# A change to a kernel

A Trainium2 kernel in Tile. Each change is traced through the code before it is run; then its result is given, and at the end why.

## The inputs

From the reference program:

~~~python
D_MODEL = 1024
BATCH = 1
SEQ = 256
DEPTH = 2
HEAD_DIM = 64
A_HEADS = 4
A_KEY_DIM = 64
A_VAL_DIM = 64
A_CHUNK = 16
B_CHANNELS = 256
B_KERNEL = 31
C_HEADS = 4
C_PATTERNS = ((128, 1), (512, 4), (2048, 16))
C_BLOCK = 64
D_HEADS = 4
D_KV_HEADS = 2
D_HALF_WINDOW = 128
ROPE_THETA = 500000.0
ROPE_DIM = HEAD_DIM // 4
FFN_DIM = 2816
N_EXPERTS = 8
TOP_K = 2
EXPERT_DIM = 3584
MOE_BLOCK = 128
A_WIDTH = A_HEADS * A_VAL_DIM
B_WIDTH = B_CHANNELS
C_WIDTH = C_HEADS * HEAD_DIM
D_WIDTH = D_HEADS * HEAD_DIM
MIX_WIDTH = A_WIDTH + B_WIDTH + C_WIDTH + D_WIDTH
IN_SIZES = (A_HEADS * A_KEY_DIM, A_HEADS * A_KEY_DIM, A_HEADS * A_KEY_DIM, A_WIDTH, A_WIDTH,
            B_CHANNELS, B_CHANNELS,
            C_WIDTH, C_WIDTH, C_WIDTH,
            D_WIDTH, D_KV_HEADS * HEAD_DIM, D_KV_HEADS * HEAD_DIM)
IN_WIDTH = sum(IN_SIZES)
DEEPNORM_ALPHA = (2 * DEPTH) ** 0.25
DEEPNORM_BETA = (8 * DEPTH) ** -0.25
LN_EPS = 1e-5
RMS_EPS = 1e-6
NEG_INF = -1e30
def setup_inputs(seed: int = 0) -> dict:
    key = jax.random.key(seed)
    ks = jax.random.split(key, 24)
    nrm = lambda k, shape, scale: jax.random.normal(k, shape, jnp.float32) * scale
    n_dense = (DEPTH + 1) // 2
    n_moe = DEPTH // 2
    return {
        "x": nrm(ks[0], (BATCH, SEQ, D_MODEL), 1.0),
        "c": nrm(ks[1], (BATCH, D_MODEL), 1.0),
        "positions": jnp.broadcast_to(jnp.arange(SEQ, dtype=jnp.int32), (BATCH, SEQ)),
        "w_ada": nrm(ks[2], (DEPTH, D_MODEL, 6 * D_MODEL), 0.1 * D_MODEL ** -0.5),
        "b_ada": nrm(ks[3], (DEPTH, 6 * D_MODEL), 0.01),
        "w_in": nrm(ks[4], (DEPTH, D_MODEL, IN_WIDTH), D_MODEL ** -0.5),
        "w_out": nrm(ks[5], (DEPTH, MIX_WIDTH, D_MODEL), DEEPNORM_BETA * MIX_WIDTH ** -0.5),
        "a_lower_bound": nrm(ks[6], (DEPTH, A_HEADS * A_KEY_DIM), 0.5),
        "a_norm_w": 1.0 + nrm(ks[7], (DEPTH, A_VAL_DIM), 0.02),
        "b_conv_w": nrm(ks[8], (DEPTH, B_KERNEL, B_CHANNELS), B_KERNEL ** -0.5),
        "b_conv_b": nrm(ks[9], (DEPTH, B_CHANNELS), 0.02),
        "b_norm_w": 1.0 + nrm(ks[10], (DEPTH, B_CHANNELS), 0.02),
        "b_norm_b": nrm(ks[11], (DEPTH, B_CHANNELS), 0.02),
        "d_sink": nrm(ks[12], (DEPTH, D_HEADS), 1.0),
        "ln_w": 1.0 + nrm(ks[13], (DEPTH, 2, D_MODEL), 0.02),
        "ln_b": nrm(ks[14], (DEPTH, 2, D_MODEL), 0.02),
        "ffn_w_up": nrm(ks[15], (n_dense, D_MODEL, 2 * FFN_DIM), D_MODEL ** -0.5),
        "ffn_w_down": nrm(ks[16], (n_dense, FFN_DIM, D_MODEL), DEEPNORM_BETA * FFN_DIM ** -0.5),
        "moe_router": nrm(ks[17], (n_moe, D_MODEL, N_EXPERTS), D_MODEL ** -0.5),
        "moe_w_up": nrm(ks[18], (n_moe, N_EXPERTS, D_MODEL, 2 * EXPERT_DIM), D_MODEL ** -0.5),
        "moe_w_down": nrm(ks[19], (n_moe, N_EXPERTS, EXPERT_DIM, D_MODEL), DEEPNORM_BETA * EXPERT_DIM ** -0.5),
    }
def setup_inputs(seed=0):
    import zlib
    import numpy as np
    out = dict(_drawn_inputs(seed))
    spreads = {}
    factors = {'b_ada': 3.317,
     'a_lower_bound': 4.691,
     'a_norm_w': 23.037,
     'b_conv_b': 4.759,
     'b_norm_w': 23.973,
     'b_norm_b': 8.0,
     'd_sink': 70.593}
    for name, (base, spread) in spreads.items():
        noise = np.random.default_rng([zlib.crc32(name.encode()), seed]).standard_normal(out[name].shape)
        drawn = base * np.exp(spread * noise) if base else spread * noise
        out[name] = __import__('jax').numpy.asarray(drawn.astype(out[name].dtype))
    for name, factor in factors.items():
        out[name] = (out[name] * factor).astype(out[name].dtype)
    return out
~~~

## The kernel

This version passes the check below. Parts that the changes do not touch are left out, as marked.

~~~python
import math
from contextlib import ExitStack
import numpy as np
import concourse.bass as bass
from concourse import mybir
F32 = mybir.dt.float32
F32R = mybir.dt.float32r
I32 = mybir.dt.int32
U32 = mybir.dt.uint32
U8 = mybir.dt.uint8
AF = mybir.ActivationFunctionType
ALU = mybir.AluOpType
AX = mybir.AxisListType
P = 128
S = 256
NB = S // P
D = 1024
KD = D // P
# ... lines 19 to 21 left out
CONV = 31
# ... lines 23 to 27 left out
NE = 8
EDIM = 3584
FB = 256
NFB = FFN // FB
NEB = EDIM // FB
# ... lines 33 to 36 left out
RING = 10
RAW = 4
KS = ((4, 5, 0, 1, 6, 7, 2, 3), (4, 5, 2, 3, 0, 1, 6, 7))
TAIL = 4
AHEAD = 1
HOLD = 3
PAIRS = 6
# ... lines 44 to 52 left out
MANY = (0, 1, 2)
FEW = (3, 4, 5, 6, 7)
ROWS = (P, P + QD, P, HD, QD, QD, QD, QD)
OVER = 1
LEAD = 4
LAST = 5
# ... lines 59 to 69 left out
        same = (s // (2 * h)) == (u // (2 * h))
# ... lines 71 to 90 left out
def lay_out(i):
# ... lines 92 to 99 left out
    aq, aff, afb, ai, ag, bv, bg, cq, ck, cv = [cols[256 * j:256 * j + 256] for j in range(10)]
# ... lines 101 to 103 left out
    order = np.concatenate([z, aq, ai, cq, ck, dq, dk, dv, cv, ag, bv, bg])
# ... lines 105 to 116 left out
    def up(w, nb):
        lead = w.shape[:-2]
        w = w.reshape(*lead, 2, 4, P, 2, nb, FB)
        k = len(lead)
        return w.transpose(*range(k), k + 4, k, k + 2, k + 1, k + 3, k + 5)
# ... lines 122 to 128 left out
OUTS = {"out": ((S, D), F32)}
def trunk(tc, a, dbg=None):
    nc = tc.nc
    ctx = ExitStack()
    V, A, T, G = nc.vector, nc.scalar, nc.tensor, nc.gpsimd
    const = ctx.enter_context(tc.tile_pool(name="const", bufs=1))
    base = ctx.enter_context(tc.tile_pool(name="base", bufs=1))
    sml = ctx.enter_context(tc.tile_pool(name="sml", bufs=2))
    psm = ctx.enter_context(tc.tile_pool(name="psm", bufs=1, space=bass.MemoryType.PSUM))
    psa = ctx.enter_context(tc.tile_pool(name="psa", bufs=2, space=bass.MemoryType.PSUM))
    def show(name, ap):
        if dbg is not None and name in dbg:
            nc.gpsimd.dma_start(a[name], ap)
    def bank(tag):
        return psm.tile([P, 512], F32, name=tag, bufs=count[tag])
    def acc2():
        return [psa.tile([P, 512], F32, name=f"acc{j}") for j in range(2)]
    mix = ExitStack()
    work = mix.enter_context(tc.tile_pool(name="mix", bufs=1))
    count = {"pa": 2, "pb": 1, "pc": 1, "wp": 4, "hT": 4, "qS": 2, "FL": 2, "qk": 2, "qT": 2, "att": 2, "attT": 2,
             "aff": 2}
    def s4(name, tag, dt=F32):
        return work.tile([P, 1024], dt, name=name, tag=tag, bufs=count.get(tag, 1))
    def s2(name, tag):
        return work.tile([P, 512], F32, name=name, tag=tag, bufs=count.get(tag, 1))
    def s1(name, dt=F32):
        return base.tile([P, 256], dt, name=name, tag="k1", bufs=8)
    lo_, hi_ = slice(0, HD), slice(HD, P)
    sc = work.tile([P, D], F32, name="sc")
    nc.scalar.dma_start(sc, a["c"].to_broadcast([P, D]))
# ... lines 159 to 161 left out
    slots, inv = small[:, 3 * P:4 * P], small[:, 4 * P:4 * P + HR]
    slots2, slots4 = small[:, PACKED:PACKED + P], small[:, PACKED + P:PACKED + 2 * P]
    turns, prior, limits = [small[:, PLACES + NE * j:PLACES + NE * j + NE] for j in range(3)]
    bac = const.tile([P, DEPTH, 6, KD], F32, name="bac")
    nc.scalar.dma_start(bac, a["b_ada_c"])
    x = const.tile([P, NB, D], F32, name="x")
    nc.scalar.dma_start(x, a["x"].rearrange("(b p) d -> p b d", p=P))
    lnc = const.tile([P, DEPTH, 2, 2, KD], F32, name="lnc")
    lbr = work.tile([P, DEPTH, NH], F32, name="lbr")
    mraw = s4("mraw", "FL")[:, 0:(len(LEVELS) + 1) * P].rearrange("p (m t) -> p m t", t=P)
    conv = work.tile([P, DEPTH, 2, CONV + 3], F32, name="conv")
    anw = work.tile([P, DEPTH, HD], F32, name="anw")
    pos = work.tile([P, NB], I32, name="pos")
    bias = work.tile([P, 2, NB, S], F32, name="bias")
    sink = const.tile([P, DEPTH * NH], F32, name="sink")
    rtr = const.tile([P, KD, NE], F32, name="rtr")
# ... lines 178 to 184 left out
    def raw(name):
        return base.tile([P, 2048], F32, name=name, tag="raw", bufs=RAW)
    def split_w(src, name):
        return halves(load_w(src, name), name)
    def load_w(src, name):
        w = raw(name)
# ... lines 191 to 209 stand in the diff
        T.matmul(ps, xl, wh, start=False, stop=last)
    def split(h, lo, src):
        A.copy(h, src)
        return V.tensor_sub(lo, src, h.bitcast(F32))
    def rsqrt(v, eps, n):
        tile_ = lambda nm: s1(nm) if n == S else sml.tile([P, n], F32, name=nm, tag=f"{nm}{n}")
        ve, y, q = tile_("rs_v"), tile_("rs_y"), tile_("rs_q")
        V.tensor_scalar(ve, v, eps, None, op0=ALU.add)
        V.tensor_scalar(y.bitcast(U32), ve.bitcast(U32), 1, None, op0=ALU.logical_shift_right)
        V.tensor_scalar(y.bitcast(I32), y.bitcast(I32), -1.0, float(0x5F3759DF), op0=ALU.mult, op1=ALU.add)
# ... lines 220 to 227 left out
        for _ in range(3):
            V.tensor_mul(q, y, y)
            V.tensor_mul(q, q, ve)
            V.tensor_scalar(q, q, -0.5, 1.5, op0=ALU.mult, op1=ALU.add)
# ... lines 232 to 235 left out
    def affine(name, ps, q, cw, cb, n=P, act=False, into=None):
        t = s2(name, "aff") if into is None else into
        for j in range(4):
            k = 4 * q + j
            sl = slice(j * n, (j + 1) * n)
            if j % 2 or act:
                A.activation(t[:, sl], ps[:, sl], AF.Identity, scale=cw[:, k:k + 1], bias=cb[:, k:k + 1])
            else:
                V.tensor_scalar(t[:, sl], ps[:, sl], cw[:, k:k + 1], cb[:, k:k + 1], op0=ALU.mult, op1=ALU.add)
        return t
    def transposed(src, b, q):
        ps = bank("pa")
# ... lines 248 to 251 left out
    def to_T(src, b, q, hT, cw, cb, act=False):
        t = affine("hTf", transposed(src, b, q), q, cw, cb, act=act)
        h, lo = [u[:, :, b * P:(b + 1) * P] for u in hT[q]]
        return split(h, lo, t.rearrange("p (j t) -> p j t", j=4))
    A.activation(sc, sc, AF.Silu)
    mods = {}
    def ada_steps(todo):
        for l, piece, k in todo:
            if k == 0:
                mods[l, piece] = const.tile([P, KD], F32, name=f"mod{l}{piece}")
# ... lines 262 to 264 left out
            for i in range(2):
                wi = w[:, D * i:D * i + D]
                V.tensor_tensor_reduce(wi, wi, sc, 1.0, 0.0, ALU.mult, ALU.add, c[:, i:i + 1])
            V.scalar_tensor_tensor(c, c, float(piece in (1, 2, 4, 5)), bac[:, l, piece, k:k + 2], op0=ALU.add, op1=ALU.add)
            yield
    ada = ada_steps([(0, p, k) for k in range(0, KD, 2) for p in (1, 0)]
                    + [(*lp, k) for lp in ((0, 2), (0, 4), (0, 3), (0, 5), (1, 1), (1, 0), (1, 2), (1, 4), (1, 3), (1, 5))
                       for k in range(0, KD, 2)])
    def feed(n):
        for _ in range(n):
            next(ada, None)
    def gate_rows(l, piece, c):
        last = (l, piece) == (DEPTH - 1, 5)
        r = (base if last else work).tile([P, D], F32, name=f"gate{l}{piece}", tag="glast" if last else "gate", bufs=1)
        for h in range(2):
            diag = s2("gdiag", "aff")
            V.tensor_mul(diag.rearrange("p (k t) -> p k t", k=4), ident[:, None, :].to_broadcast([P, 4, P]),
                         c[:, 4 * h:4 * h + 4, None].to_broadcast([P, 4, P]))
            ps = bank("pc")
            T.matmul(ps, ones, diag, start=True, stop=True)
            A.copy(r[:, 512 * h:512 * h + 512], ps)
        return r
    def ln_cols(l, j, sc1, sh):
        cw, cb = [const.tile([P, KD], F32, name=f"{n}{l}{j}") for n in ("cw", "cb")]
# ... lines 289 to 292 left out
    def residual(b, y, g1):
        t = s4("ln_t", "qk")
        st = sml.tile([P, 2, 6], F32, name="bn_st")
        for q in range(2):
            n = slice(512 * q, 512 * q + 512)
            V.tensor_mul(t[:, n], y[q], g1[:, n])
            V.scalar_tensor_tensor(x[:, b, n], x[:, b, n], ALPHA, t[:, n], op0=ALU.mult, op1=ALU.add)
# ... lines 300 to 302 left out
        return mv, rsqrt(mv[:, 1:2], LN_EPS, 1)
    def normalise(b, mv, r):
        xh = s4("ln_xh", "qT")
        return xh, V.tensor_scalar(xh, x[:, b], mv[:, 0:1], r, op0=ALU.subtract, op1=ALU.mult)
    def norm_affine(l, j, xn, scale=1.0):
        for q in range(2):
# ... lines 309 to 315 stand in the diff
                wb.append(t)
            for b in range(NB):
                G.tensor_mul(x[:, b, n], xn[b][:, n], wb[0])
                G.tensor_add(x[:, b, n], x[:, b, n], wb[1])
    cos = work.tile([P, NB, HR], F32, name="cos")
    sin = work.tile([P, NB, HR], F32, name="sin")
    def rotary_tables():
# ... lines 323 to 335 left out
        for c in (c1, c2, c3):
            V.scalar_tensor_tensor(an, n_f, -c, an, op0=ALU.mult, op1=ALU.add)
        lim = 3.1415925
        V.tensor_scalar(an, an, lim, -lim, op0=ALU.min, op1=ALU.max)
        A.activation(sin, an, AF.Sin)
        A.activation(an, an, AF.Abs)
        V.tensor_scalar(an, an, -1.0, math.pi / 2, op0=ALU.mult, op1=ALU.add)
        A.activation(cos, an, AF.Sin)
    lbt = const.tile([P, NH], F32, name="lbt")
    direction = const.tile([P, 2], F32, name="direction")
    for j, rows in enumerate((lo_, hi_)):
# ... lines 347 to 349 left out
    def lower_bounds():
# ... lines 351 to 355 left out
        A.activation(e, e, AF.Exp)
# ... lines 357 to 362 left out
        V.tensor_scalar(omlb, lbt, -1.0, 1.0, op0=ALU.mult, op1=ALU.add)
    masks = work.tile([P, len(LEVELS) + 1, P], U8, name="masks")
    cu = work.tile([P, S + 2 * PAD], F32, name="cu")
    cup = work.tile([P, 2, S + 2 * PAD], F32R, name="cup")
    for e in (0, PAD + S):
        V.memset(cu[:, e:e + PAD], 0.0)
        for i in range(2):
            A.activation(cup[:, i, e:e + PAD], ident[:, 0:PAD], AF.Copy, scale=0.0)
    def mixer(l, hT, meanwhile):
        def weights(chunk):
            for q in range(2):
                w = early if (l, chunk, q) == (0, 0, 0) else load_w(a["w_in"][l, chunk, q], "win")
                for j, w in enumerate(halves(w, "win")):
                    for i in range(2):
                        yield 4 * q + 2 * j + i, [t[:, 512 * i:512 * i + 512] for t in w]
            feed(PROJ[l])
        def tokens(chunk, out):
            ac = acc2()
# ... lines 381 to 387 left out
        def channels(chunk):
            ac = [acc2() for _ in range(2)]
# ... lines 390 to 441 left out
        for what in ORDER[l]:
# ... lines 443 to 452 left out
        for what in "abc":
# ... lines 454 to 456 left out
    def project_out(l, yT):
# ... lines 458 to 461 left out
        def step(k, b, w, hs=range(2)):
            wh, wl = w
# ... lines 464 to 467 left out
        ws = {}
# ... lines 469 to 479 left out
    def group_a_gates(l, pz):
        F, U = s4("gF", "FL"), s4("gU", "U")
# ... lines 482 to 518 left out
        ps = [products(b, U, W) for b in range(NB)]
# ... lines 520 to 566 left out
    def group_b(l, yh, yl):
        y = s2("cy", "cy").rearrange("p (j t) -> p j t", j=2)
        wj = lambda t: conv[:, l, 0, t:t + 1]
        wp = work.tile([P, 2, CONV], F32R, name="conv_w")
        split(wp[:, 0], wp[:, 1], conv[:, l, 1, 0:CONV])
        ps = bank("pc")[:, 0:S]
# ... lines 573 to 586 left out
        ps = bank("pa").rearrange("p (b n) -> p b n", b=NB)
# ... lines 588 to 598 left out
        ps = bank("pa").rearrange("p (j t) -> p j t", j=2)
# ... lines 600 to 605 left out
    def group_cd(l, qk, vc, put):
# ... lines 607 to 630 left out
        for h in range(NH):
            heads.append((0, h // 2, 2 + h // 2, (lo_, hi_)[h % 2], lambda sb, h=h: vc[:, sb, h * HD:(h + 1) * HD]))
        for h in range(NH):
            kv = h // 2
            heads.append((1, h % 2, 2, (lo_, hi_)[kv],
                          lambda sb, kv=kv: qk[1][:, sb, 384 + kv * HD:384 + (kv + 1) * HD]))
        for g in range(2):
            y = s2("ycd", "ycd").rearrange("p (b n) -> p b n", b=NB)
            for b in range(NB):
                ls = sml.tile([P, NH], F32, name="ls")
                pairs = (((0, 2), (1, 3)), ((0, 1), (2, 3)))[g]
                ac = acc2()
                pT = []
                for i, pair in enumerate(pairs):
                    hs = slice(pair[0], pair[1] + 1, pair[1] - pair[0])
                    ps = ac[i].rearrange("p (h t) -> p h t", h=2)
                    for j, h in enumerate(pair):
                        ti, qc, kc, rows, _ = heads[4 * g + h]
                        T.matmul(ps[:, j], qv[ti][rows, qc, b * P:(b + 1) * P], qv[ti][rows, kc, :], start=True, stop=True)
                    s = s2("att", "att").rearrange("p (h t) -> p h t", h=2)
                    mx, nm = [sml.tile([P, 2], F32, name=n) for n in ("mx", "nm")]
                    for j in range(2):
                        V.tensor_tensor_reduce(s[:, j], ps[:, j], bias[:, g, b], 0.125, -3e38, ALU.add, ALU.max, mx[:, j:j + 1])
# ... lines 654 to 657 left out
                    for j, h in enumerate(pair):
                        A.activation(s[:, j], s[:, j], AF.Exp, bias=nm[:, j:j + 1], accum_out=ls[:, h:h + 1])
                    if g == 1:
                        es = sml.tile([P, 2], F32, name="es")
                        V.tensor_add(es, sk, nm)
                        A.activation(es, es, AF.Exp)
                        V.tensor_add(ls[:, hs], ls[:, hs], es)
                    pt = bank("pb")
# ... lines 666 to 668 left out
                    pT.append(s2("attT", "attT"))
                    A.copy(pT[i], pt)
                    yield
                po = bank("pb")
                for i, pair in enumerate(pairs):
                    for j, h in enumerate(pair):
# ... lines 675 to 682 left out
    def glu_up(ws, *rows):
        ps = [bank("pa") for _ in rows]
        for i, w in enumerate(ws):
            for k in (2 * i, 2 * i + 1):
                wh, wl = [t[:, 512 * (k % 2):512 * (k % 2) + 512] for t in w]
                for p, x_ in zip(ps, rows):
                    mm3(p, *x_(k), wh, wl, k == 0, k == KD - 1)
        return [glu_finish(glu_gate(p)) for p in ps]
    def glu_gate(p):
        g = s1("g_act")
# ... lines 693 to 705 stand in the diff
            T.transpose(ps2[:, j * P:(j + 1) * P], g[:, j * P:(j + 1) * P], ident)
        gh, gl = [s1(n, F32R).rearrange("p (j t) -> p j t", j=2) for n in ("g_h", "g_l")]
        split(gh, gl, ps2[:, 0:FB].rearrange("p (j t) -> p j t", j=2))
        return gh, gl
    def glu_down(ac, g, wd, first, last):
        gh, gl = g
        for h in range(2):
            n = slice(512 * h, 512 * h + 512)
            for j in range(2):
                wh, wl = wd[j]
                mm3(ac[h], gh[:, j], gl[:, j], wh[:, n], wl[:, n], first and j == 0, last and j == 1)
    def up_weights(src):
        for q in range(2):
            yield from split_w(src[q], "wup")
    def ffn(hT):
        accs = [acc2() for _ in range(NB)]
        rows = [lambda k, tb=slice(b * P, (b + 1) * P): [t[:, k % 4, tb] for t in hT[k // 4]] for b in range(NB)]
        def downs(f, gs):
            wd = split_w(a["f_dn"][f], "fdn")
            for b in range(NB):
                glu_down(accs[b], gs[b], wd, f == 0, f == NFB - 1)
        prev = None
        for f in range(NFB):
            gs = glu_up(up_weights(a["f_up"][f]), *rows)
            if prev is not None:
                downs(f - 1, prev)
            prev = gs
            feed(FEED[f])
            if f == 5:
# ... lines 735 to 746 stand in the diff
        many, few = blocks_of(*MANY), blocks_of(*FEW)
        rest, end = many[LEAD:], (len(few) - LAST) / len(few)
# ... lines 749 to 759 stand in the diff
        nc.sync.dma_start(ring[n % RING], a["m_up"][e, f, i] if i < 2 else a["m_dn"][e, f])
    def start_fetching():
        for i in range(RING):
            ring.append(raw("ring") if i < RAW else work.tile([P, 2048], F32, name="rawb", bufs=RING - RAW))
            fetch(i)
    def moe(xn, cw, cb, g2):
        lg = sml.tile([P, NB, NE], F32, name="lg")
        of = const.tile([P, 4 * NB, NE], F32, name="of")
        ind, gate, rank = [of[:, NB * j:NB * j + NB] for j in range(3)]
        V.tensor_copy(of[:, 4 * NB - 1], slots[:, 0:NE])
        tops = []
        for b in range(NB):
            hf = [affine("hTr", transposed(xn[b], b, q), q, cw, cb) for q in range(2)]
            ps = bank("pc")
            for k in range(KD):
                T.matmul(ps[:, 0:NE], hf[k // 4][:, (k % 4) * P:(k % 4 + 1) * P], rtr[:, k], start=k == 0, stop=k == KD - 1)
            V.tensor_copy(lg[:, b], ps[:, 0:NE])
# ... lines 777 to 782 left out
            o2 = sml.tile([P, 2, NE], F32, name="oh2")
            for j in range(2):
                V.tensor_scalar(o2[:, j], slots[:, 0:NE], tf[:, j:j + 1], None, op0=ALU.is_equal)
            V.tensor_add(ind[:, b], o2[:, 0], o2[:, 1])
            tops.append((top, o2))
        show("d_lg", lg)
        ps = bank("pc")
        T.matmul(ps[:, 0:NE], tri, ind[:, 0], start=True, stop=True)
# ... lines 791 to 794 left out
        V.tensor_copy(of[:, 2 * NB:3 * NB + 1], ps[:, 0:24].rearrange("p (b e) -> p b e", e=NE))
        cnt = const.tile([P, 3, NE], I32, name="cnt")
        def gates():
            for b, (top, o2) in enumerate(tops):
# ... lines 799 to 801 left out
                A.activation(d, d, AF.Sigmoid)
# ... lines 803 to 805 left out
        pairs.extend(work.tile([P, 2, 1024], F32R, name=f"pair{i}") for i in range(PAIRS))
        accs = [t for _ in range(2) for t in acc2()]
        def columns(t, n, at=0):
            return t[:, at:at + KD * n * 2].rearrange("p (k t j) -> p k t j", k=KD, j=2)
        xes = [columns(work.tile([P, KD * P * 2], F32R, name=f"xe{i}"), P) for i in range(2)]
        xls = [work.tile([P, KD * HD], F32, name=f"xl{i}") for i in range(2)]
        xov = work.tile([P, KD * QD], F32, name="xov")
        pTs, pTl = [[work.tile([P, NB, P], F32, name=f"{n}{i}") for i in range(2)] for n in ("pT", "pTl")]
        pTo = work.tile([P, NB, P], F32, name="pTo")
        inT = const.tile([P, 5 * NB, NE], F32, name="inT")
        def take_turns():
            key = sml.tile([P, NE], F32, name="key")
            V.scalar_tensor_tensor(key, of[:, 3 * NB], float(NE), prior, op0=ALU.mult, op1=ALU.add)
            big = s1("big").rearrange("p (m e) -> p m e", e=NE)
            V.tensor_tensor(big[:, 0:NE], key[:, None, :].to_broadcast([P, NE, NE]), key[:, :, None].to_broadcast([P, NE, NE]), op=ALU.is_gt)
            place_ = sml.tile([P, NE], F32, name="place")
            V.tensor_reduce(place_, big[:, 0:NE], axis=AX.X, op=ALU.add)
            one = s1("one")[:, 0:NE * NE].rearrange("p (m e) -> p m e", e=NE)
            V.tensor_tensor(one, turns[:, :, None].to_broadcast([P, NE, NE]), place_[:, None, :].to_broadcast([P, NE, NE]), op=ALU.is_equal)
            for h in range(2):
                o = of[:, 4 * h:4 * h + 4]
                big = s1("big").rearrange("p (j m e) -> p j m e", j=4, e=NE)
                V.tensor_mul(big, o[:, :, None, :].to_broadcast([P, 4, NE, NE]), one[:, None].to_broadcast([P, 4, NE, NE]))
                V.tensor_reduce(inT[:, 4 * h:4 * h + 4], big, axis=AX.X, op=ALU.add)
            V.tensor_scalar(inT[:, 4 * NB:5 * NB], inT[:, 2 * NB:3 * NB], float(-P), None, op0=ALU.add)
            V.tensor_copy(cnt[:, 1:3], inT[:, 3 * NB:3 * NB + 2])
            fit = sml.tile([P, NE], F32, name="fit")
            V.tensor_tensor(fit, inT[:, 3 * NB], limits, op=ALU.is_le)
            V.tensor_reduce(place_[:, 0:1], fit, axis=AX.X, op=ALU.min)
            V.tensor_copy(cnt[:, 0, 0:1], place_[:, 0:1])
            who.extend(nc.values_load(cnt[0:1, 2, q:q + 1], engines=[mybir.EngineType.SP], min_val=0, max_val=NE - 1) for q in range(NE))
        def of_turn(q, r):
            t = inT if q or r else of
# ... lines 839 to 845 stand in the diff
            for h in range(2):
                ps = bank(tag)
                for k in range(4):
                    kk = 4 * h + k
                    for b in range(NB):
                        T.matmul(ps[:, k * n:(k + 1) * n], xn[b][:, kk * P:(kk + 1) * P], sel[:, b, 0:n], start=b == 0, stop=b == NB - 1)
                yield from LAG
                t = affine("xef", ps, h, cw, cb, n, into=None if xr is None else xr[:, 4 * h:4 * h + 4].rearrange("p k t -> p (k t)"))
                if xe is not None:
                    split(*[xe[:, 4 * h:4 * h + 4, :, j] for j in range(2)], t[:, 0:4 * n].rearrange("p (k t) -> p k t", k=4))
# ... lines 856 to 862 stand in the diff
            ps = bank("pc").rearrange("p (k t) -> p k t", k=4)
            for b in range(NB):
                T.transpose(ps[:, b], wgt[:, b], ident)
            yield from LAG
            V.tensor_copy(pT, ps[:, 0:NB])
# ... lines 868 to 874 stand in the diff
            return ys
        def scatter(n, ys, pT):
            for h in range(2):
                c, p = slice(512 * h, 512 * h + 512), lies(n, h)
                for b in range(NB):
                    ps = bank("pc")
# ... lines 881 to 896 stand in the diff
            pf = bank("pb")[:, 0:4 * n]
            for c in range(4 // m):
                T.transpose(pf[:, c * P:(c + 1) * P], s[:, c * P:(c + 1) * P], ident)
            pf = pf.rearrange("p (u j t) -> p u j t", u=2, j=2) if n == QD else pf.rearrange("p (j u t) -> p u j t", u=2, j=2)
            g = s1("pk_g")[:, 0:2 * n].rearrange("p (j t) -> p j t", j=2)
            A.activation(g, pf[:, 0], AF.Silu)
            V.tensor_mul(g, g, pf[:, 1])
            return g
        def tiled_down(n, ac, g, wd, first, last):
            if n == QD:
                for h in range(2):
                    for j in range(2):
                        i = 2 * h + j
                        T.matmul(ac[n * i:n * i + n], g[:, j], wd[:, D * j + 512 * h:D * j + 512 * h + 512], start=first, stop=last)
            else:
                for j in range(2):
# ... lines 913 to 962 stand in the diff
                while queue and next(queue[0], queue) is queue:
                    queue.pop(0)
        def drain():
            while queue:
                tick()
        def small_place(t, n):
            return t[:, 0:KD * n].rearrange("p (k t) -> p k t", k=KD)
        def place_of(q):
            if q in MANY:
                i = MANY.index(q) % 2
                return P, xes[i], pTs[i]
            i = FEW.index(q) % 2
            return ROWS[q], small_place(xls[i], ROWS[q]), pTl[i]
        def prepare(q, r, n, to, pT):
# ... lines 977 to 983 stand in the diff
                parts[q] = [(n, to, accs[0:2] if n == P else accs[2:3])]
            parts[OVER].append((QD, small_place(xov, QD), accs[3:4]))
            def prepare_turn(q):
                coming[q] = prepare(q, 0, *place_of(q))
                queue.append(coming[q])
# ... lines 989 to 1010 stand in the diff
                nc.sync.dma_start(ln[:, r], a["ln"][1, 1, r:r + 1, :].to_broadcast([P, D]))
            mv = sml.tile([P, NB, 2], F32, name="bn_mv2")
            for b in range(NB):
                st = sml.tile([P, 2, 6], F32, name="bn_st")
                for h in range(2):
                    c = slice(512 * h, 512 * h + 512)
                    if n:
                        p = lies(n, h)
                        ps = bank("pa")
                        T.matmul(ps, pT[p, b], ys[h][p], start=True, stop=True)
                        V.tensor_add(x[:, b, c], x[:, b, c], ps)
                    V.bn_stats(st[:, h], x[:, b, c])
                V.bn_aggr(mv[:, b], st)
            r = rsqrt(mv[:, :, 1], LN_EPS, NB)
            for b in range(NB):
                for h in range(2):
                    c = slice(512 * h, 512 * h + 512)
                    V.scalar_tensor_tensor(x[:, b, c], x[:, b, c], mv[:, b, 0:1], ln[:, 0, c], op0=ALU.subtract, op1=ALU.mult)
                    V.scalar_tensor_tensor(x[:, b, c], x[:, b, c], r[:, b:b + 1], ln[:, 1, c], op0=ALU.mult, op1=ALU.add)
                    (nc.sync if h else nc.scalar).dma_start(a["out"][b * P:(b + 1) * P, c], x[:, b, c])
        def alone(q, *ns):
            parts = []
            for r, n in enumerate(ns):
                to = xes[r] if n == P else small_place(xls[r], n)
# ... lines 1035 to 1041 stand in the diff
        def any_turn(q, n, kinds=((P, P), (P, HD), (P,), (HD,))):
            most = S if not q else min(S, 2 * S // q)
            if len(kinds) == 1:
                alone(q, *kinds[0])
                return
            over_ = sum(kinds[1])
# ... lines 1048 to 1054 left out
        def one_after_the_other():
            kept, plan[:] = plan[:], one_by_one()
            for q in range(NE):
                any_turn(q, nc.values_load(cnt[0:1, 1, q:q + 1], min_val=0, max_val=S))
            finish()
            plan[:] = kept
        for _ in rows(0, 0, P, xes[0], None, "pa"):
            pass
# ... lines 1063 to 1073 stand in the diff
    src = [x[:, b] for b in range(NB)]
    for l in range(DEPTH):
        hT = halves_T(f"hT{l}")
        last = {}
        for q in range(2):
            if l == 0:
# ... lines 1080 to 1085 left out
        if l > 0:
            held.extend([done] + [last[0, 1]] * HOLD)
# ... lines 1088 to 1098 left out
        ys = accs
        xn = []
        if l == 0:
            hT = halves_T("hTf")
            for b in range(NB):
                t, done = normalise(b, *residual(b, ys[b], g1))
                xn.append(t)
                last = [to_T(t, b, q, hT, cw, cb) for q in range(2)]
            held.extend([done] + [last[0]] * HOLD)
        else:
            st = [residual(b, ys[b], g1) for b in range(NB)]
            mix.close()
            work = ctx.enter_context(tc.tile_pool(name="moe", bufs=1))
            count = {"pa": 2, "pb": 1, "pc": 1, "qk": 1, "qT": 2, "aff": 2}
            start_fetching()
            xn, done = zip(*[normalise(b, *st[b]) for b in range(NB)])
            held.extend([done[-1]] * (2 * AHEAD))
        norm_affine(l, 0, xn, ALPHA if l == DEPTH - 1 else 1.0)
        show(f"d_x{l}", x)
        if l == 0:
# ... lines 1119 to 1121 left out
            src, done = zip(*[normalise(b, *residual(b, accs[b], g2)) for b in range(NB)])
            done = done[-1]
# ... lines 1124 to 1128 left out
def kernel(**inputs):
    import concourse.bacc as bacc
    import concourse.tile as tile
    from concourse.bass_utils import run_bass_kernel_spmd
# ... lines 1133 to 1135 left out
    for k, (shape, dt) in OUTS.items():
# ... lines 1137 to 1141 left out
~~~

## The check

Each version is built for the chip and then run in the instruction-level simulator with its race detector on. The run must end, and the outputs must be finite and agree with the reference within bounds. A version can fail by a data race, a semaphore race, a deadlock, NaN or inf, wrong values, a read of memory that it has not written, or a refusal by the build. The simulator fills memory that was never written with NaN and refuses most reads of bytes that still belong to an earlier tile. Tile gives a tile its slot at its first write; tiles of one tag take their slots in the order in which the code first writes them, while other ready work may be reordered; a deadlock over slots is found when the kernel is built.

## Change 1, to the kernel above

~~~diff
--- before.py
+++ after.py
@@ -191,19 +191,15 @@
         nc.sync.dma_start(w, src)
         return w
     held = []
-    def halves(w, name, at=None):
+    def halves(w, name):
         out = []
         for j in range(2):
-            wj = w[:, 1024 * j:1024 * j + 1024]
-            if at is not None:
-                pair = pairs[taken[0] % PAIRS]
-                taken[0] += 1
-            else:
-                pair = work.tile([P, 2, 1024], F32R, name=f"{name}{j}", tag="wp", bufs=count["wp"])
-            with tc.issue_after(held.pop(0).ins) if held else ExitStack():
-                split(pair[:, 0], pair[:, 1], wj)
-            out.append((pair[:, 0], pair[:, 1]))
+            out.append(half(w, j, work.tile([P, 2, 1024], F32R, name=f"{name}{j}", tag="wp", bufs=count["wp"])))
         return out
+    def half(w, j, pair):
+        with tc.issue_after(held.pop(0).ins) if held else ExitStack():
+            split(pair[:, 0], pair[:, 1], w[:, 1024 * j:1024 * j + 1024])
+        return pair[:, 0], pair[:, 1]
     def mm3(ps, xh, xl, wh, wl, first, last):
         T.matmul(ps, xh, wh, start=first, stop=False)
         T.matmul(ps, xh, wl, start=False, stop=False)
@@ -309,7 +305,7 @@
             n = slice(512 * q, 512 * q + 512)
             wb = []
             for r in range(2):
-                t = base.tile([P, 512], F32, name="lnr", tag="lnr", bufs=2)
+                t = base.tile([P, 512], F32, name="lnr", tag="lnr", bufs=3)
                 nc.gpsimd.dma_start(t, a["ln"][l, j, r:r + 1, n].to_broadcast([P, 512]))
                 if scale != 1.0:
                     G.tensor_scalar(t, t, scale, None, op0=ALU.mult)
@@ -693,13 +689,6 @@
         A.activation(g, p[:, 0:FB], AF.Silu)
         V.tensor_mul(g, g, p[:, FB:2 * FB])
         return g
-    def glu_products(ws, x_):
-        p = bank("pa")
-        for i, w in enumerate(ws):
-            for k in (2 * i, 2 * i + 1):
-                wh, wl = [t[:, 512 * (k % 2):512 * (k % 2) + 512] for t in w]
-                mm3(p, *x_(k), wh, wl, k == 0, k == KD - 1)
-        return glu_gate(p)
     def glu_finish(g):
         ps2 = bank("pb")
         for j in range(2):
@@ -735,12 +724,6 @@
                 mods["gate"] = gate_rows(0, 5, mods[0, 5])
         downs(NFB - 1, prev)
         return accs
-    def parts_in(order):
-        for k in range(len(order) + 2):
-            if k < len(order):
-                yield from ((*order[k], i) for i in range(2))
-            if k >= 2:
-                yield (*order[k - 2], 2)
     def blocks_of(*turns_):
         return [(q, f) for q in turns_ for f in range(NEB)]
     def lanes_merged():
@@ -749,11 +732,54 @@
         at = [((i + 0.5) / len(rest) * end, 0, b) for i, b in enumerate(rest)]
         at += [((i + 0.5) / len(few), 1, b) for i, b in enumerate(few)]
         return many[:LEAD] + [b for _, _, b in sorted(at)]
+    def in_lanes():
+        got = {w + k: [] for w in "UGD" for k in "mfo"}
+        out = []
+        def put_(s, what, k):
+            for q, f in got[what + k]:
+                out.append((s, what, q, f, int(k == "o")))
+                if what != "D":
+                    got["UGD"["UGD".index(what) + 1] + k].append((q, f))
+            got[what + k] = []
+        order = lanes_merged()
+        for s in range(len(order) + 2):
+            q, f = order[s] if s < len(order) else (None, None)
+            if q in MANY:
+                got["Um"].append((q, f))
+                if q == OVER:
+                    got["Uo"].append((q, f))
+                gated, ready = got["Gm"], got["Dm"]
+                got["Gm"], got["Dm"] = [], []
+                put_(s, "U", "m")
+                fresh, got["Gm"] = got["Gm"], gated
+                put_(s, "G", "m")
+                later, got["Dm"] = got["Dm"], ready
+                put_(s, "D", "m")
+                got["Gm"], got["Dm"] = fresh, later
+            else:
+                put_(s, "G", "f")
+                put_(s, "G", "o")
+                put_(s, "U", "o")
+                if q is not None:
+                    got["Uf"].append((q, f))
+                put_(s, "U", "f")
+                put_(s, "D", "f")
+                put_(s, "D", "o")
+                put_(s, "D", "m")
+                put_(s, "G", "m")
+        assert not any(got.values())
+        return out
+    def in_turn(q, n=1):
+        return [(k, what, q, k - lag, i) for k in range(NEB + 2) for lag, what in enumerate("UGD") for i in range(n) if 0 <= k - lag < NEB]
+    def parts_of(what):
+        return {"U": (0, 1), "G": (), "D": (2,)}[what]
+    def parts_in(program):
+        return list(dict.fromkeys((q, f, i) for _, what, q, f, _ in program for i in parts_of(what)))
     def one_by_one():
-        return [p for q in range(NE) for p in parts_in(blocks_of(q))]
-    plan = list(parts_in(lanes_merged()))
+        return [p for q in range(NE) for p in parts_in(in_turn(q))]
+    plan = parts_in(in_lanes())
     assert all(q == 0 for q, _, _ in plan[:RING]) and plan[:RING] == one_by_one()[:RING]
-    ring, pairs, who, taken = [], [], [], [0]
+    ring, pairs, who = [], [], []
     def fetch(n):
         q, f, i = plan[n]
         e = who[q] if q else 0
@@ -839,7 +865,7 @@
             return [[t[:, j + b, q:q + 1] for b in range(NB)] for j in ((4 if r else 2) * NB, 0, NB)]
         def rows(q, r, n, xe, xr, tag="pc"):
             rank, ind, _ = of_turn(q, r)
-            sel = work.tile([P, NB, P], F32, name="sel")
+            sel = work.tile([P, NB, P], F32, name="sel", tag="sel")
             for b in range(NB):
                 V.tensor_scalar(sel[:, b, 0:n], slots[:, 0:n], rank[b], ind[b], op0=ALU.is_equal, op1=ALU.mult)
             yield
@@ -856,7 +882,7 @@
         def back(q, r, n, pT):
             rank, _, gate = of_turn(q, r)
             ids = {P: slots, HD: slots2, QD: slots4}[n]
-            wgt = work.tile([P, NB, P], F32, name="wgt")
+            wgt = work.tile([P, NB, P], F32, name="wgt", tag="sel")
             for b in range(NB):
                 V.tensor_scalar(wgt[:, b], ids, rank[b], gate[b], op0=ALU.is_equal, op1=ALU.mult)
             yield
@@ -868,7 +894,8 @@
         def lies(n, h):
             return slice(0, P) if n == P else slice(HD * h, HD * h + HD)
         def taken_out(n, ac):
-            ys = [base.tile([P, 512], F32, name="y_e", tag="lnr", bufs=2) for _ in range(2)] if n == P else [work.tile([P, 512], F32, name="y_f", bufs=2)] * 2
+            ys = [base.tile([P, 512], F32, name="y_e", tag="lnr", bufs=3) for _ in range(2 if n == P else 1)]
+            ys = [ys[0], ys[-1]]
             for h in range(2):
                 p = lies(n, h)
                 V.tensor_mul(ys[h][p], ac[h if n == P else 0][p], g2[p, 512 * h:512 * h + 512])
@@ -881,16 +908,24 @@
                     T.matmul(ps, pT[p, b], ys[h][p], start=True, stop=True)
                     yield from LAG
                     V.tensor_add(x[:, b, c], x[:, b, c], ps)
-        def tiled_sums(n, ws, xr):
+        def up_products(n, ws, xr):
+            ps = bank("pa")
+            if n == P:
+                for i, w in enumerate(ws):
+                    for k in (2 * i, 2 * i + 1):
+                        wh, wl = [t[:, 512 * (k % 2):512 * (k % 2) + 512] for t in w]
+                        mm3(ps, xr[:, k, :, 0], xr[:, k, :, 1], wh, wl, k == 0, k == KD - 1)
+                return ps
             m = P // n
             w = 512 // m
-            ps = bank("pa")
             for k in range(KD):
                 for i in range(m):
                     c = 512 * (k % 4) + w * i
                     T.matmul(ps[n * i:n * i + n, 0:w], xr[:, k], ws[k // 4][:, c:c + w], start=k == 0, stop=k == KD - 1)
-            s = s2("pk", "aff")[:, 0:w]
-            A.copy(s, ps[:, 0:w])
+            return ps[:, 0:w]
+        def tiled_take(ps):
+            s = work.tile([P, 256], F32, name="pk", bufs=2)[:, 0:ps.shape[1]]
+            A.copy(s, ps)
             return s
         def tiled_gate(n, s):
             m = P // n
@@ -913,50 +948,72 @@
                     for h in range(2):
                         T.matmul(ac[n * h:n * h + n], g[:, j], wd[:, D * j + 512 * h:D * j + 512 * h + 512],
                                  start=first and j == 0, stop=last and j == 1)
-        def split_part(q, f, i):
-            n = plan.index((q, f, i))
-            return ahead[n] if n in ahead else halves(ring[n % RING], "wup" if i < 2 else "mdn", True)
-        def over_with(q, f, i):
-            n = plan.index((q, f, i))
-            if n + RING < len(plan):
-                fetch(n + RING)
-        def used(q, f, which, parts, do):
-            split_ = [w for i in which for w in split_part(q, f, i)] if any(p[0] == P for p in parts) else None
-            tiled = any(p[0] < P for p in parts)
-            if not tiled:
-                for i in which:
-                    over_with(q, f, i)
-            tiles = [ring[plan.index((q, f, i)) % RING] for i in which]
-            out = [do(p, split_ if p[0] == P else tiles) for p in parts]
-            if tiled:
-                for i in which:
-                    over_with(q, f, i)
-            return out
-        def steps(order, parts, at=lambda *step: None):
-            taken[0] = 2 * AHEAD
-            ups, gs = {}, {}
-            def up(p, ws):
-                return glu_products(ws, lambda k: (p[1][:, k, :, 0], p[1][:, k, :, 1])) if p[0] == P else tiled_sums(p[0], ws, p[1])
-            def gate_(q, u):
-                return [glu_finish(v) if p[0] == P else tiled_gate(p[0], v) for p, v in zip(parts[q], u)]
-            for k in range(len(order) + 2):
-                if k < len(order):
-                    q, f = order[k]
+        def run(program, parts, at=lambda *step: None):
+            many = lambda op: parts[op[2]][op[4]][0] == P
+            uses = {}
+            for o, op in enumerate(program):
+                for i in parts_of(op[1]):
+                    uses.setdefault(plan.index((op[2], op[3], i)), []).append(o)
+            todo = []
+            for n, os in uses.items():
+                os = [o for o in os if many(program[o])]
+                todo += [(n, j, os[0], os[-1]) for j in range(2)] if os else []
+            split_, done, left = {}, set(), [min(uses), 0]
+            ahead = list(first) if min(uses) == 0 else []
+            def released(n, os):
+                uses[n] = [o for o in uses[n] if o not in os]
+                if not uses[n]:
+                    done.add(n)
+                while left[0] in done:
+                    if left[0] + RING < len(plan):
+                        fetch(left[0] + RING)
+                    left[0] += 1
+            def split_until(step, o):
+                while left[1] < len(todo):
+                    t = left[1]
+                    n, j, first, _ = todo[t]
+                    if program[first][0] > step or t >= PAIRS and todo[t - PAIRS][3] > o:
+                        return
+                    if t == len(ahead):
+                        ahead.append(half(ring[n % RING], j, pairs[t % PAIRS]))
+                    split_.setdefault(n, []).append(ahead[t])
+                    left[1] += 1
+                    if j:
+                        released(n, [p for p in uses[n] if many(program[p])])
+            sums, gs = {}, {}
+            before = None
+            for o, op in enumerate(program):
+                s, what, q, f, r = op
+                n, xr, ac = parts[q][r]
+                if s != before:
+                    at("next", q, f)
+                    before = s
+                if what == "G":
+                    u = sums.pop((q, f, r))
+                    gs[q, f, r] = glu_finish(u) if n == P else tiled_gate(n, u)
+                    continue
+                if what == "U" and r == 0:
                     at("up", q, f)
-                    ups[k] = used(q, f, (0, 1), parts[q], up)
-                if 1 <= k <= len(order):
-                    gs[k - 1] = gate_(order[k - 1][0], ups.pop(k - 1))
-                if k >= 2:
-                    q, f = order[k - 2]
-                    of_part = {id(p): g for p, g in zip(parts[q], gs.pop(k - 2))}
-                    def down(p, ws):
-                        if p[0] == P:
-                            glu_down(p[2], of_part[id(p)], ws, f == 0, f == NEB - 1)
-                        else:
-                            tiled_down(p[0], p[2][0], of_part[id(p)], ws[0], f == 0, f == NEB - 1)
-                    used(q, f, (2,), parts[q], down)
-                    at("done", q, f)
-                tick(2)
+                use = [plan.index((q, f, i)) for i in parts_of(what)]
+                if n == P:
+                    split_until(s, o - 1)
+                    ws = [w for i in use for w in split_[i]]
+                else:
+                    ws = [ring[i % RING] for i in use]
+                if what == "U":
+                    ps = up_products(n, ws, xr)
+                elif n == P:
+                    glu_down(ac, gs.pop((q, f, r)), ws, f == 0, f == NEB - 1)
+                else:
+                    tiled_down(n, ac[0], gs.pop((q, f, r)), ws[0], f == 0, f == NEB - 1)
+                for i in use:
+                    if n < P:
+                        released(i, [o])
+                if what == "U":
+                    split_until(s + 1, o)
+                    sums[q, f, r] = glu_gate(ps) if n == P else tiled_take(ps)
+                elif f == NEB - 1:
+                    at("done", q, r)
         queue = []
         def tick(n=1):
             for _ in range(n):
@@ -977,7 +1034,6 @@
             yield from rows(q, r, n, to if n == P else None, None if n == P else to)
             yield from back(q, r, n, pT)
         def lanes():
-            order = lanes_merged()
             parts, coming = {}, {}
             for q in range(NE):
                 n, to, _ = place_of(q)
@@ -989,22 +1045,33 @@
                 if q == OVER:
                     coming[q] = prepare(q, 1, QD, small_place(xov, QD), pTo)
                     queue.append(coming[q])
+            sums = []
+            program = in_lanes()
+            end = program[-1][2]
             def at(step, q, f):
                 lane = MANY if q in MANY else FEW
-                if step == "up" and f == 0:
-                    while coming.get(q) in queue:
+                if step == "next":
+                    tick()
+                elif step == "done":
+                    if q != end:
+                        n, _, ac = parts[q][f]
+                        while sum(u for t, u in sums if t in queue) + (2 if n == P else 1) > 3:
+                            tick()
+                        sums.append((scatter(n, taken_out(n, ac), pTo if f else place_of(q)[2]), 2 if n == P else 1))
+                        queue.append(sums[-1][0])
+                else:
+                    if f == 0:
+                        while coming.get(q) in queue:
+                            tick()
+                    if f == 2 and q != lane[-1]:
+                        prepare_turn(lane[lane.index(q) + 1])
+                    if q in MANY:
                         tick()
-                if step == "up" and f == 2 and q != lane[-1]:
-                    prepare_turn(lane[lane.index(q) + 1])
-                if step == "done" and f == NEB - 1 and order[-1] != (q, f):
-                    for i, (n, _, ac) in enumerate(parts[q]):
-                        queue.append(scatter(n, taken_out(n, ac), pTo if i else place_of(q)[2]))
             prepare_turn(FEW[0])
-            steps(order, parts, at)
+            run(program, parts, at)
             drain()
-            q = order[-1][0]
-            n, _, ac = parts[q][0]
-            finish(n, taken_out(n, ac), place_of(q)[2])
+            n, _, ac = parts[end][0]
+            finish(n, taken_out(n, ac), place_of(end)[2])
         def finish(n=None, ys=None, pT=None):
             ln = ring[len(plan) % RING].rearrange("p (r d) -> p r d", r=2)
             for r in range(2):
@@ -1035,7 +1102,7 @@
                 for _ in prepare(q, r, n, to, pTs[r]):
                     pass
                 parts.append((n, to, accs[2 * r:2 * r + 2]))
-            steps(blocks_of(q), {q: parts})
+            run(in_turn(q, len(ns)), {q: parts})
             for (n, _, ac), pT in zip(parts, pTs):
                 for _ in scatter(n, taken_out(n, ac), pT):
                     pass
@@ -1063,11 +1130,10 @@
         gates()
         for _ in back(0, 0, P, pTs[0]):
             pass
-        ahead = {}
-        ahead.update({n: split_part(*plan[n]) for n in range(AHEAD)})
+        first = [half(ring[t // 2], t % 2, pairs[t]) for t in range(2 * AHEAD)]
         take_turns()
         with tc.If(nc.values_load(cnt[0:1, 0, 0:1], min_val=0, max_val=1) > 0) as c:
-            with tc.manual_schedule(engines={mybir.EngineType.PE}):
+            with tc.manual_schedule(engines={mybir.EngineType.PE, mybir.EngineType.Activation, mybir.EngineType.DVE}):
                 lanes()
         with c.Else():
             one_after_the_other()
~~~

### Trace

1. Hunks in order.
   - `halves` loses its ring form; `half(w, j, pair)` splits one half.
   - `lnr` in `base` goes from 2 to 3 slots of 2 KiB.
   - `glu_products` is removed.
   - `in_lanes`, `in_turn`, `parts_of` and a new `parts_in` build the program and `plan`.
   - `sel` and `wgt` share tag `sel`, one slot.
   - `taken_out` drops `y_f` and uses 1 or 2 `lnr` slots.
   - `up_products`/`tiled_take` replace `tiled_sums`; `pk` is a new tag, 2 slots of 1 KiB.
   - `run` replaces `steps`: ring release, six `pairs`, early splits.
   - `lanes` limits the scatters; `alone` calls `run`.
   - `first` replaces `ahead`; `manual_schedule` now also covers ACT and DVE.

2. Plan start. Step 0 emits U0; step 1 U1, G0; step 2 U2, G1, D0; step 3 U3, G2, D1. The parts are 2+2+2+1+2+1 = 10. `in_turn(0)` gives U0, U1, U2, D0, U3, D1 in the same order. The assert on `plan[:RING]` holds. Later, `left` starts at `min(uses)`, which is 42q in the one-by-one plan.

3. Merge spacing. NEB = 3584/256 = 14, so `many` has 42 and `few` 70 blocks. After LEAD, 38 remain over 65/70: spacing 0.0244 against 0.0143 for few. So at least one few step lies between any two later many steps. First few at 0.0071, first rest many at 0.0122. The last many falls at 0.916, so the end is turn 7 and the tail steps with `q` None run G f, D f. `end` is 7.

4. `pk` has 2 slots. Could three be live? A few step runs `put_(s, "G", "f")`, `put_(s, "G", "o")`, then U o, U f. By step 3 `Uo` holds at most one block per few step. Both old tiles are transposed before the two new copies. In `alone`, U(k) is copied before G(k-1), so two are live there as well. Two slots suffice, and 512//m is at most 256, which fits `pk`.

5. PSUM. `accs` holds 4 banks, `pa` 2, `pb` 1, `pc` 1: eight. `pa` is read by `glu_gate` or `tiled_take` right after its matmuls and the early splits. `pb` is consumed inside `glu_finish` or `tiled_gate`. Only `queue[0]` advances in `tick`, so one generator holds `pc` at a time. Code order on PE, ACT and DVE therefore never asks for a bank whose last reader is later in the code.

6. `k1` has 8 slots. In the lead: g(k), g(k-1), gh/gl(k-2), then gh/gl(k-1): six. A few step adds `pk_g` for f and o, consumed by D f and D o in that same step. In the two-part `alone`, g(k) 2, g(k-1) 2 and gh/gl(k-2) 4 fill eight before G(k-1). Is that a deadlock? `run(in_turn(q, len(ns)), ...)` is under `c.Else()`, outside `manual_schedule`, so D(k-2), which needs none of G(k-1), may go first. The removed `steps` had this same U, G, D order and lifetimes, and D does not read anything that waits. It closes on that independence.

7. Six `pairs`. Lead todo: U0 halves t=0–3, U1 4–7, U2 8–11, D0 12–13. U1 needs t=6,7, displacing t=0,1, last used by U0, before `o - 1`. U2 displaces 2–5, done. D0 displaces 6,7, done. In the steady pattern u(k) 4, d(k-1) 2, u(k+1) 4, each u displaces u(k). Where Do precedes Dm, d(k) enters before u(k+1): d(k) displaces d(k-1) or the start of u(k), and u(k+1) displaces u(k) or d(k-1), all used by then. In the reverse transition u(k+2) displaces d(k) and the start of u(k+1), both used by then. With two parts of P rows, `todo[t - PAIRS][3] > o` holds back the halves that would displace those of the current U until U r=1 has run. `split_[i]` is complete at each use.

8. Ring. Can a part be read before its `fetch` is emitted? A part stays unreleased only while a tiled use remains. In turn 1 the U parts wait for Uo in the next few step and D for Do. The worst window, in turn 1, is d, two Uf parts, one Df, two more Uf parts, one more Df, plus the next early split, of the next d: under ten. Few parts are released at the op that uses them. `released` advances `left` in order, and the next DMA into `ring[n % RING]` follows the last split or matmul in code. The Trainium skill says DMA order must come from completion semaphores; those are Tile's, from the recorded accesses of the tile.

9. `first`. t = 0, 1 use `ring[0]`, `pairs[0]`, `pairs[1]`, written outside the If and taken by `ahead = list(first)` when `min(uses) == 0`. `split_until` assigns a local `first`, but `run` reads the outer one, so the name is bound. If turn 0 has only tiled parts, `todo` is empty and nothing breaks.

10. `lnr` under fixed order. Many scatters hold 2, others 1; `while sum(...) > 3: tick()` finishes older ones before `taken_out` writes. A generator leaves `queue` only after its last matmul reading `ys`. `finish` comes after `drain()`. For n < P, `[ys[0], ys[-1]]` is one tile, halves 0–63 and 64–127 from `lies`, both written before the scatter reads them.

11. `sel`/`wgt`. `rows` completes before `back` in `prepare`, so all `sel` matmuls precede the first `wgt` write. Closed by `yield from rows` before `yield from back`.

12. Operand buffers. D(0,13) falls no later than many step (1,1), so scatter 0 is queued before `prepare_turn(2)` at f == 2, which rewrites `pTs[0]`. Few D lags one few step, so q-1 is done by (q,1); `pTl` is safe likewise. `coming[1]` is the OVER preparation, last in the FIFO, and U(1,0) waits for it before Uo reads `xov`. `accs[0:2]` is read by `taken_out` in `at("done", ...)` before D(1,0) is emitted.

13. Fixed order across engines. Every slot and datum an op needs comes from code before it by steps 4–12, so the three ordered queues form no cycle. New operands: ACT reads PSUM fp32 and writes SBUF `pk`; PE writes PSUM only. Both are allowed. The Trainium skill states that Scalar and Vector may read PSUM provided bank access is kept apart, which the tile dependencies do.

14. Space. In the MoE phase: `lnr` +2, `y_f` −4, merged `sel` −1, `pk` +2 KiB: a net loss of 1 KiB. In the mix phase `base` grows by 2 KiB; that total cannot be formed, as many allocations are left out. This stays the unclosed risk.

15. Weighing. No printed line yields a certain fault. The riskiest access is the early split reading `ring[n % RING]` into `pairs[t % PAIRS]` under fixed ACT and DVE order; it is closed by `todo[t - PAIRS][3] > o` together with `released`. A slot deadlock would be the next likeliest fault, then mix-phase space. The forecast is a pass.

Verdict before the run: it passes the check (chance of passing: 77 in 100).

### Result

The version passed the check. It also gave the right result on a Trainium2 chip.

## Why change 1 passed

A near version deadlocked:

~~~text
DeadlockException: Deadlock detected!
Tile pc_7677 (needed by I-7678, InstMatmult from kernel.py::877) is waiting for a slot of tag 'pc' (without tag= or offset=, a tile's tag is its name) of pool 'psm' (bufs=1); all of that tag's slots are held by pc_7556.
Tile xef_7670 (needed by I-7671, InstTensorScalarPtr from kernel.py::240) is waiting for a slot of tag 'aff' of pool 'moe' (bufs=2); all of that tag's slots are held by pk_7614, pk_7649.
If the tiles on a line above must be live at the same time, raise bufs= for their tag or give some of them another tag.
  line 1198, in kernel: with tile.TileContext(nc) as tc:
~~~

From that version to this one (the hunks that bear on the fault; 9 others are left out):

~~~diff
--- before.py
+++ after.py
@@ -924,5 +925,5 @@
             return ps[:, 0:w]
         def tiled_take(ps):
-            s = s2("pk", "aff")[:, 0:ps.shape[1]]
+            s = work.tile([P, 256], F32, name="pk", bufs=2)[:, 0:ps.shape[1]]
             A.copy(s, ps)
             return s
~~~

The easiest place to break is `xef`, which a queued `rows` writes during `tick()` while blocks are in flight. A few step emits `put_(s, "U", "o")` and `put_(s, "U", "f")`. Their two `tiled_take` copies stay live until `tiled_gate` in the next few step, across the ticks of any many step between.

The line that keeps this right is `work.tile([P, 256], F32, name="pk", bufs=2)`. It gives the two copies their own two slots and leaves both `aff` slots to the preparation.

The near version wrote `s2("pk", "aff")`. Its message shows both `aff` slots of pool `moe` held by `pk_7614` and `pk_7649`, with `xef_7670` waiting. It also shows matmul I-7678 waiting for `pc`, held by `pc_7556`. Likely `xef_7670` is the copy that reads `pc_7556`. The transposes that would free the `pk` tiles then stand behind I-7678 in the PE order fixed by `manual_schedule`.

The kernel before the change also put `pk` in `aff`. There `steps` called `tick(2)` after the previous block's gate, and the ticks at `f == 0` came before the new block's copy, so at most one `pk` was live at a tick and at least one slot remained.

The deciding rule, from code and message: under a fixed order, the work that frees a slot must not stand behind an instruction of its engine that waits for that slot, directly or through other waits. The chip run was also right.

The trace in hindsight. The forecast was right. Step 4 decided most: "Two slots suffice" recounts correctly, since both old copies are transposed before the two new ones. Step 5's single active generator supports it.

No step examines `xef` on `aff`, so step 13's "Every slot and datum an op needs comes from code before it by steps 4–12" was not established for that tag.

Step 8 is false in "A part stays unreleased only while a tiled use remains": turn 0's parts have no tiled use in `lanes`, yet stay until `half` has split their second half, because `released` runs under `if j:`. Its "under ten" lists the parts of the window but never totals them. Step 7's "before `o - 1`" is off by one: U0 is op 0, which is `o - 1` itself for U1, and the test `> o` still lets that split through.

The pass settles step 14's open mix-phase space, which rested on left-out allocations; its net loss of 1 KiB recounts correctly.

To carry over. When a change fixes the order of more engines and lengthens a tile's life across interleaved helper work, count for each shared tag the tiles live at every point where the helper runs, including the helper's own tile.
